# A change to a kernel

A Trainium2 kernel in Tile. Each change is traced through the code before it is run; then its result is given, and at the end why.

## The inputs

From the reference program:

~~~python
D_MODEL = 1024
BATCH = 1
SEQ = 256
DEPTH = 2
N_MIXERS = 3
N_HEADS = 8
HEAD_DIM = D_MODEL // N_HEADS
ROT_DIM = HEAD_DIM // 4
ROPE_THETA = 500000.0
MOBA_BLOCK = 256
MOBA_TOPK = 3
Q_CHUNK = 16
POOL_WINDOWS = (2, 4, 8, 16)
N_POOL_GROUPS = len(POOL_WINDOWS)
POOL_GROUP_DIM = D_MODEL // N_POOL_GROUPS
CONV_WIDTH = 3
D_FF = 4 * D_MODEL
NORM_EPS = 1e-6
NEG_INF = -1e30
DEPTH_2 = 1
N_MEM = 256
SSD_EXPAND = 2
D_INNER = SSD_EXPAND * D_MODEL
SSD_HEAD_DIM = 64
SSD_HEADS = D_INNER // SSD_HEAD_DIM
SSD_GROUPS = 4
SSD_STATE = 128
CONV_WIDTH_2 = 4
SSD_CHUNK = 128
XBC_DIM = D_INNER + 2 * SSD_GROUPS * SSD_STATE
MLA_HEADS = 16
QK_NOPE_DIM = 64
QK_ROPE_DIM = 32
QK_HEAD_DIM = QK_NOPE_DIM + QK_ROPE_DIM
V_HEAD_DIM = 64
Q_LORA_RANK = 384
KV_LORA_RANK = 256
ROPE_THETA_2 = 10000.0
Q_BLOCK = 128
XA_HEADS = 4
XA_HEAD_DIM = D_MODEL // XA_HEADS
N_EXPERT_GROUPS = 4
EXPERTS_PER_GROUP = 8
N_EXPERTS = N_EXPERT_GROUPS * EXPERTS_PER_GROUP
TOP_K = 2
D_EXPERT = 256
def setup_inputs(seed=0):
    out = dict(first_inputs(seed))
    for name, value in second_inputs(seed + 1).items():
        if name != "x":
            out[name + "_2"] = value
    return out
def setup_inputs(seed=0):
    import zlib
    import numpy as np
    out = dict(_drawn_inputs(seed))
    spreads = {}
    factors = {'conv_b_2': 2.972,
     'ssd_norm_2': 3.568,
     'q_a_norm_2': 5.51,
     'kv_a_norm_2': 8.0,
     'norm_xattn_2': 8.0,
     'norm_mem_2': 8.0,
     'norm_moe_2': 3.189,
     'b_router_group_2': 6.037,
     'b_router_expert_2': 7.08,
     'norm_final_2': 2.809}
    for name, (base, spread) in spreads.items():
        noise = np.random.default_rng([zlib.crc32(name.encode()), seed]).standard_normal(out[name].shape)
        drawn = base * np.exp(spread * noise) if base else spread * noise
        out[name] = jnp.asarray(drawn.astype(out[name].dtype))
    for name, factor in factors.items():
        out[name] = (out[name] * factor).astype(out[name].dtype)
    return out
~~~

## The kernel

This version passes the check below. Parts that the changes do not touch are left out, as marked.

~~~python
import heapq
import math
from contextlib import ExitStack
import numpy as np
import concourse.bass as bass
import concourse.bacc as bacc
import concourse.tile as tile
from concourse import mybir
from concourse.bass_utils import run_bass_kernel_spmd as _run
F32 = mybir.dt.float32
F32R = mybir.dt.float32r
BF16 = mybir.dt.bfloat16
I32 = mybir.dt.int32
AF = mybir.ActivationFunctionType
OP = mybir.AluOpType
AX = mybir.AxisListType
PSUM = bass.MemoryType.PSUM
D = 1024
# ... lines 19 to 26 stand in the diff
class Host:
    def __init__(self, inp):
        g = {k: np.asarray(v) for k, v in inp.items() if np.size(v)}
        self.g = g
        wq = g["attn_w_qkv"][0]
        self.qk = np.concatenate([wq[:, m * 1024 + i * 256:m * 1024 + i * 256 + 256] for i in range(4) for m in range(2)],
                                 axis=1)
        win = g["w_in_2"][0]
        self.g1 = np.concatenate([win[:, OFF_QA:OFF_QA + 384], win[:, OFF_DT:OFF_DT + 32],
                                  win[:, OFF_KR:OFF_KR + 32]], axis=1)
        kvb = g["w_kv_b_2"][0].reshape(256, 16, 128)
        self.kvb = np.concatenate([np.concatenate([kvb[:, 4 * i:4 * i + 4, :64].reshape(256, 256),
                                                   kvb[:, 4 * i:4 * i + 4, 64:].reshape(256, 256)], axis=1)
                                   for i in range(4)], axis=1)
        self.router = np.concatenate([g["w_router_group_2"][0], g["w_router_expert_2"][0]], axis=1)
    def chunk(self, key):
# ... lines 43 to 80 left out
        if n == "wo2":
            return _blk(g["w_o_2"][0], a[0], 1, 0, 1024)
        if n == "xk":
            return _blk(g["w_xkv_2"][0], 0, 8, a[0] * 128, a[0] * 128 + 128)
        if n == "xv":
            nn, c = a
            return _blk(g["w_xkv_2"][0], 2 * c, 2, 1024 + nn * 512, 1536 + nn * 512)
        if n == "xq":
# ... lines 89 to 96 stand in the diff
            w = np.concatenate([wg[c * 256:c * 256 + 256], wu[c * 256:c * 256 + 256]], axis=1)
            return _blk(w, 0, 2, 0, 512)
        if n == "ed":
            return _blk(g["w_exp_down_2"][0, a[0]], a[1], 1, 0, 1024)
        raise KeyError(key)
class Consts:
    def __init__(self):
        self.off = {}
        self.parts = []
        self.n = 0
    def add(self, name, arr):
        arr = np.asarray(arr, np.float32)
        self.off[name] = (self.n, arr.shape[1])
        self.parts.append(arr)
        self.n += arr.shape[1]
POOL_W = (2, 4, 8, 16)
def make_consts(inp):
    g = {k: np.asarray(v) for k, v in inp.items() if np.size(v)}
    c = Consts()
    col = lambda v: np.asarray(v).reshape(-1, 128).T
    row = lambda v: np.broadcast_to(np.asarray(v).reshape(1, -1), (128, np.size(v)))
    c.add("cw", g["conv_w_2"][0].reshape(4, 24, 128).transpose(2, 1, 0).reshape(128, 96))
    c.add("cb", col(g["conv_b_2"][0]))
    c.add("dtb", row(g["dt_bias_2"][0]))
    c.add("alog", row(g["a_log_2"][0]))
    c.add("dsk", row(g["d_skip_2"][0]))
    c.add("rb", row(np.concatenate([g["b_router_group_2"][0], g["b_router_expert_2"][0]])))
    f1 = (np.float64(500000.0) ** (-np.arange(0, 32, 2) / 32.0)).astype(np.float32)
# ... lines 125 to 131 stand in the diff
    c.add("iota", row(s.astype(np.float32)))
    c.add("pri", row(np.array([4, 3, 2, 1, 8, 7, 6, 5, 4, 3, 2, 1], np.float32)))
    r64 = np.arange(128)
# ... lines 135 to 137 left out
    return c, np.ascontiguousarray(np.concatenate(c.parts, axis=1))
# ... lines 139 to 166 left out
class Chunk:
    def __init__(self, hi, lo):
        self.hi, self.lo, self.done = hi, lo, False
    def col(self, i, n):
        s = slice(i * n, i * n + n)
        return self.hi[:, s], self.lo[:, s]
class Stream:
    def __init__(self, nc, pool, wd, order):
        self.nc, self.wd, self.order = nc, wd, order
        self.rec = []
# ... lines 177 to 182 stand in the diff
        self.rings[-1][2:] = [0, 0]
    def _slot(self, used, col):
        for r in self.rings:
# ... lines 186 to 220 stand in the diff
            return Chunk(Any(), Any())
# ... lines 222 to 234 stand in the diff
    def spawn(self, gen, delay=0.0):
        h = Handle()
        self.push(self.clk + delay, gen, h)
        if delay <= 0:
            self.pump()
        return h
    def _step(self):
        due, _, gen, h = heapq.heappop(self.heap)
        self.clk = max(self.clk, due)
        try:
# ... lines 245 to 250 stand in the diff
    def wait(self, *hs):
        while not all(h.done for h in hs):
            self._step()
    def main(self, *gens):
# ... lines 255 to 263 stand in the diff
            self.sch.wait(h)
    def tok(self, k, t):
        self._wait(k, t)
        ts = slice(t * 128, t * 128 + 128)
        return self.hi[:, k, ts], self.lo[:, k, ts]
    def all(self, k):
        self._wait(k, 0)
        self._wait(k, 1)
        return self.hi[:, k, :], self.lo[:, k, :]
(R_MIX0, R_MLP0, R_MIX1, R_PSC, R_MLP1, R_FIN, R_MIX2, R_QKV, R_SSD0, R_SSD1, R_XA, R_MEM, R_MOE, R_FIN2) = range(14)
def build(nc, tc, dram, coff, order, dump=None):
    V, A, G, T_ = nc.vector, nc.scalar, nc.gpsimd, nc.tensor
    real = order is not None
    mark = getattr(dump, "mark", lambda n: None) if real else (lambda n: None)
    if real and hasattr(dump, "wrap"):
        T_ = dump.wrap(T_)
    es = ExitStack()
    def pool(name, stack=None):
        cm = tc.tile_pool(name=name, bufs=1, reuse_waits="tile")
        return (stack or es).enter_context(cm)
    sb = pool("sb")
# ... lines 285 to 291 stand in the diff
    def mm(out, a, b, start, stop, n, f32=False):
        T_.matmul(out, a, b, start=start, stop=stop)
        sch.clk += (4 * max(n, 60) if f32 or n < 256 else n) / 2400.0
    def tr(out, in_):
        T_.transpose(out, in_, ident)
        sch.clk += 0.11
    def mm3(out, a, b, n, first, last):
        mm(out, a[0], b[0], first, False, n)
        mm(out, a[0], b[1], False, False, n)
        mm(out, a[1], b[0], False, last, n)
# ... lines 302 to 305 left out
    def load_row(i):
        r = sb.tile([128, D], F32, name="row", bufs=2)
        G.dma_start(r, dram["rows"][i])
        return r
    row0 = sb.tile([128, D], F32, name="row", bufs=2)
    A.dma_start(row0, dram["rows"][R_MIX0])
    cst = sb.tile([128, ncst], F32, name="cst")
# ... lines 313 to 323 stand in the diff
    def a_ps():
        return pp.tile([128, 512], F32, name="psa", bufs=4)
    def acc4():
        return [[a_ps(), a_ps()], [a_ps(), a_ps()]]
    def t2():
        return sb.tile([128, 512], F32, name="t2", bufs=6)
    def small(w=8, nm="sml", b=16):
        return sb.tile([128, w], F32, name=nm, bufs=b)
    HS = [slice(0, 512), slice(512, 1024)]
# ... lines 333 to 348 stand in the diff
            V.tensor_scalar(h, y, y, vh, OP.mult, OP.mult)
            V.tensor_scalar(y, h, 1.5, y, OP.add, OP.mult)
    def transp(src, nk, dst, k0, t):
        p = w_ps()
        for i in range(nk):
            tr(p[:, i * 128:i * 128 + 128], src[:, i * 128:i * 128 + 128])
        pv = p[:, :nk * 128].rearrange("p (k t) -> p k t", k=nk)
        ts = slice(t * 128, t * 128 + 128)
        h = dst.hi[:, k0:k0 + nk, ts]
        A.activation(h, pv, AF.Copy)
        V.tensor_tensor(dst.lo[:, k0:k0 + nk, ts], pv, h.bitcast(F32), op=OP.subtract)
    def split_ps(p, hi, lo):
        A.activation(hi, p, AF.Copy)
        V.tensor_tensor(lo, p, hi.bitcast(F32), op=OP.subtract)
# ... lines 363 to 379 stand in the diff
        for key, kp in keys:
            c = S.get(key, kp * N)
            for t in range(2):
                for i in range(kp):
                    mm3(p[t][:, :N], xt.tok(k + i, t), c.col(i, N), N, k + i == 0, k + i == nk - 1)
                    yield
                if k + kp == nk:
# ... lines 387 to 389 left out
    def proj_feat(keys, nk, xt, evac, halves=False):
        def part(o, c, ks):
            for k in ks:
                w = c.col(k, 128)
                xh, xl = xt.all(k)
# ... lines 395 to 399 left out
        for j in range(0, len(keys), 2):
            if halves and j == 0:
                cs_ = [S.get(keys[i], nk * 128) for i in range(2)]
# ... lines 403 to 416 left out
    def outer(keys, ks, nk, xt, acc):
        for key, k in zip(keys, ks):
            c = S.get(key, 1024)
            for t in range(2):
                for n in range(2):
                    mm3(acc[t][n], xt.tok(k % xt.mod, t), c.col(n, 512), 512, k == 0, k == nk - 1)
# ... lines 423 to 432 stand in the diff
                    yield
                after(t, n)
    use = {}
    def acquire(nm, n):
        while use.get(nm, 0) >= n:
            yield 0.4
        use[nm] = use.get(nm, 0) + 1
# ... lines 440 to 524 left out
    mix = ExitStack()
    mp = pool("mix", mix)
    Rt = [mp.tile([128, 2048], F32R, name="R%d" % i) for i in range(4)]
    k8 = lambda r: r.rearrange("p (k t) -> p k t", t=256)
    X0 = XT(sch, k8(Rt[0]), k8(Rt[1]))
    X2 = XT(sch, k8(Rt[2]), k8(Rt[3]))
    xt1 = ExitStack()
    S.extend(pool("ext1", xt1), 1, 2)
    rs = small(16, "rs", 2)
    def pre_norm(t, n, row, r, fin=None):
        def chain():
            xs = t2()
            V.tensor_tensor(xs, x[:, t, HS[n]], row[:, HS[n]], OP.mult)
# ... lines 538 to 558 stand in the diff
            rope(qk[:, t, :].rearrange("p (h e) -> p h e", e=128)[:, :, 0:32], cs[:, t, 0], 4)
        return f
    def l0_proj(i):
        if i >= 2:
            sch.wait(*hands[i - 2])
        qk = bp.tile([128, 2, 512], F32, name="qk", bufs=2)
        v = bp.tile([128, 2, 256], F32, name="v", bufs=2)
# ... lines 566 to 569 left out
        for h in range(2):
            sl = lambda b, h=h: (lambda t: qk[:, t, b + h * 128:b + h * 128 + 128])
# ... lines 572 to 581 left out
    def l0_wo(c):
        sch.wait(*hands[c])
# ... lines 584 to 590 left out
    def l0_tail(after):
        sch.wait(*hands[3])
# ... lines 593 to 600 left out
    def resid(acc, t, n, scale=None):
        xs = x[:, t, HS[n]]
        if scale is None:
            V.tensor_tensor(xs, acc[t][n], xs, OP.add)
        else:
            V.scalar_tensor_tensor(xs, acc[t][n], scale, xs, OP.mult, OP.add)
# ... lines 607 to 634 left out
        ks = list(range(28, 32))
# ... lines 636 to 645 left out
    band = lp.tile([128, 4 * 384 + 1024], F32, name="band")
# ... lines 647 to 649 left out
    def full_norm(src, row, dst, r, t):
        for n in range(2):
            sq_acc(src(n), 512, r[:, n:n + 1])
        yield 1.2
        rsqrt(r[:, 2:3], r[:, 0:1], D, r[:, 1:2])
        for n in range(2):
            V.scalar_tensor_tensor(dst(n), src(n), r[:, 2:3], row[:, HS[n]], OP.mult, OP.mult)
    def mem_norm(dst, mem, row):
        def chain(t):
            r = small()
            xs = [t2(), t2()]
            yield from full_norm(lambda n: mem[:, t, HS[n]], row, lambda n: xs[n], r, t)
            yield 4.0
            for n in range(2):
                transp(xs[n], 4, dst, n * 4, t)
# ... lines 665 to 690 left out
    def band_mm(t):
        for hf in range(2):
            p = w_ps()
            for i in range(4):
# ... lines 695 to 697 left out
                ks = slice(k * 128, k * 128 + 128)
# ... lines 699 to 708 left out
            hi = X0.hi[:, hf * 4:hf * 4 + 4, ts]
# ... lines 710 to 727 left out
    X0.need = {}
    sch.main(kproj(0))
    sch.wait(xn_h[0])
    sch.main(band_mm(0), kproj(1))
    sch.wait(xn_h[1])
# ... lines 733 to 740 left out
    r4 = small(16, "r4", 1)
    def after_m1(acc, t, n):
        resid(acc, t, n, r3[:, t * 8 + 3:t * 8 + 4])
        o = t * 8
        xs = x[:, t, HS[n]]
        sq_acc(xs, 512, r4[:, o + n:o + n + 1])
        V.tensor_tensor(xs, xs, row_f[:, HS[n]], OP.mult)
        sq_acc(xs, 512, r4[:, o + 2 + n:o + 3 + n])
        if n:
# ... lines 750 to 769 stand in the diff
            if i == 215:
                S.shrink()
            yield
    sch.main(m1())
    pl.close()
    b1.close()
    xt1.close()
# ... lines 777 to 780 left out
    zt = bp.tile([128, 2, 2048], F32, name="zt")
    g1t = bp.tile([128, 2, 448], F32, name="g1t")
# ... lines 783 to 789 left out
    def lora_norm(src, d, row, dst, t):
        def chain():
            r = small()
            sq_acc(src, d, r[:, 0:1])
            yield 1.0
            rsqrt(r[:, 1:2], r[:, 0:1], d)
            xs = t2()[:, :d]
            V.scalar_tensor_tensor(xs, src, r[:, 1:2], row, OP.mult, OP.mult)
            yield 3.5
            transp(xs, d // 128, dst, 0, t)
        dst.need[0, t] = sch.spawn(chain())
# ... lines 801 to 812 left out
    def mla_proj(hg):
        if hg >= 2:
            sch.wait(*mh[hg - 2])
# ... lines 816 to 838 left out
    last = [0.0]
    def mixgen(*parts):
        left = []
# ... lines 842 to 859 left out
        for _ in range(n):
# ... lines 861 to 870 left out
    tri = C("tri")
    def mo_gen():
        for k in range(8):
            sch.wait(*(h for g in mh for i, h in enumerate(mh[g]) if g * 4 + i <= 2 * k + 1))
# ... lines 875 to 893 left out
    ep = pool("s1", s1_)
# ... lines 895 to 901 left out
        A.activation(e, e, AF.Exp, scale=-1.0)
# ... lines 903 to 917 left out
        ones = ep.tile([128, 128], F32, name="ones")
# ... lines 919 to 981 left out
    sch.wait(setup_h, *conv_h.values())
# ... lines 983 to 990 left out
    ep = pool("s2", s2_)
# ... lines 992 to 1038 left out
                st = ep.tile([128, 512], F32, name="st", bufs=1)
# ... lines 1040 to 1092 left out
    def so(g):
        while g not in ssd_h:
            sch._step()
        sch.wait(ssd_h[g])
# ... lines 1097 to 1103 left out
    sch.wait(all_h, *ssd_h.values())
# ... lines 1105 to 1111 left out
    def merge(acc, t, n):
        def chain():
            m = t2()
            V.tensor_tensor(m, acc[t][n], sig[:, t, HS[n]], OP.mult)
            V.tensor_tensor(m, m, ymla[:, t, HS[n]], OP.add)
            yield 2.0
            transp(m, 4, X0, n * 4, t)
        X0.need[n, t] = sch.spawn(chain())
    xa = ExitStack()
    ap_ = pool("xa", xa)
    mem = ap_.tile([128, 2, D], F32, name="mem")
# ... lines 1123 to 1130 left out
    ks = list(range(12, 16))
# ... lines 1132 to 1134 left out
    def after_mix(t, n):
        resid(acc2, t, n)
        if n:
            def chain():
                r = small()
                us = [t2(), t2()]
                yield from full_norm(lambda n: x[:, t, HS[n]], row_x, lambda n: us[n], r, t)
                yield 4.0
                for m in range(2):
                    transp(us[m], 4, X0, m * 4, t)
# ... lines 1145 to 1153 stand in the diff
                c.done = t == 1
        yield from outer_tail([("wo2", k) for k in range(4, 8)], list(range(4, 8)), 8, [X0] * 4, acc2, after_mix)
    new_need = {}
    mem_norm(memT, mem, row_k)
    sch.main(wo2())
    X0.need = new_need
    dmp("x_mix", x)
# ... lines 1161 to 1170 left out
    def xa_head(h):
# ... lines 1172 to 1180 left out
        for t in range(2):
            A.activation(sm[:, t * 256:t * 256 + 256], p[:, t * 256:t * 256 + 256], AF.Exp, bias=nm[:, t:t + 1],
                         scale=1.0 / 16.0, accum_out=nm[:, 2 + t:3 + t])
# ... lines 1184 to 1199 left out
        split_ps(p, X2.hi[:, 2 * h:2 * h + 2, :].rearrange("p k t -> p (k t)"),
                 X2.lo[:, 2 * h:2 * h + 2, :].rearrange("p k t -> p (k t)"))
    mark("xq")
    for h in range(4):
        sch.main(xq_proj(h))
    mark("xo")
    acc3 = acc4()
    for h in range(2):
# ... lines 1208 to 1259 stand in the diff
        V.tensor_tensor(o, o, C("pri", po, po + w).unsqueeze(1).to_broadcast([128, 2, w]), OP.mult)
        b = e2(1)
# ... lines 1262 to 1300 stand in the diff
    ein = e2(8)
    em = ep.tile([128, 2, 4, 8], F32, name="em")
    V.tensor_tensor(em, lg[:, :, 4:36].rearrange("p t (g e) -> p t g e", g=4), og.unsqueeze(3).to_broadcast([128, 2, 4, 8]),
                    OP.mult)
    V.tensor_reduce(ein, em.rearrange("p t g e -> p t e g"), AX.X, OP.add)
    m1_ = e2(1)
    V.tensor_reduce(m1_, ein, AX.X, OP.max)
    o1 = first_hot(ein, m1_, 8, 4)
# ... lines 1309 to 1313 left out
    dd = e2(1)
    V.tensor_tensor(dd, m2_, m1_, OP.subtract)
    A.activation(dd, dd, AF.Exp)
    s1 = e2(1)
    V.tensor_single_scalar(s1, dd, 1.0, OP.add)
    V.reciprocal(s1, s1)
# ... lines 1320 to 1330 stand in the diff
    V.tensor_single_scalar(cn[:, 4:8], cn[:, 0:4], 128.5, OP.is_gt)
    V.tensor_reduce(cn[:, 0:1], cn[:, 4:8], AX.X, OP.add)
    V.tensor_tensor(cn[:, 4:8], cn[:, 4:8], C("pgrp"), OP.mult)
# ... lines 1334 to 1353 stand in the diff
        ah = ep.tile([128, 2, 128], F32R, name="ah", bufs=2)
        al = ep.tile([128, 2, 128], F32R, name="al", bufs=2)
        split_ps(q[:, 0:256].rearrange("p (k t) -> p k t", k=2), ah, al)
        out.extend([ah, al])
    def gate_up(p, c, ck, xh):
        for i in range(2):
            mm3(p, xh(2 * c + i), ck.col(i, 512), 512, c + i == 0, c == 3 and i == 1)
# ... lines 1361 to 1367 stand in the diff
            yl = ep.tile([128, 512], F32R, name="yl", bufs=2)
# ... lines 1369 to 1413 stand in the diff
    sch.wait(*(st["s", g] for g in range(4)))
    dmp("x_moe", x)
    mark("if")
    rc = nc.values_load(cni[0:1, 0:1], min_val=0, max_val=1)
# ... lines 1418 to 1427 stand in the diff
            raw = sb.tile([128, CH], F32, name="raw", bufs=RB)
            hi = sb.tile([128, CH], F32R, name="whi", bufs=HB)
            lo = sb.tile([128, CH], F32R, name="wlo", bufs=HB)
            nc.sync.dma_start(raw, dram["wex"][bass.ds(rg, 1), off].rearrange("a p n -> p (a n)") if real else 0)
            A.activation(hi, raw, AF.Copy)
            V.tensor_tensor(lo, raw, hi.bitcast(F32), op=OP.subtract)
            return Chunk(hi, lo)
# ... lines 1435 to 1463 stand in the diff
    moe = [("gu", e, i) if i < 4 else ("ed", e, i - 4) for e in range(32) for i in range(6)]
    lay = [(k, w) for k, w in rec if k[0] not in ("gu", "ed")] + [(k, 1024) for k in moe]
    offs, parts, o = {}, [], 0
    for key, w in lay:
        a = np.ascontiguousarray(h.chunk(key))
        assert a.shape == (128, w), (key, a.shape, w)
        parts.append(a.reshape(-1))
        offs[key] = o
        o += a.size
    order = [(k, w, offs[k]) for k, w in rec]
    assert sorted(offs) == sorted(k for k, _ in rec)
    exo = offs["gu", 0, 0]
    wst = np.concatenate(parts)
    tm = lambda a: np.ascontiguousarray(np.asarray(a).reshape(2, 128, -1).transpose(1, 0, 2))
    pos = np.stack([np.asarray(g["positions"])[0].reshape(2, 128), np.asarray(g["positions_2"])[0].reshape(2, 128)], axis=1)
    pos = np.ascontiguousarray(pos.reshape(4, 128).T).astype(np.int32)
    vecs = [g["norm_mix"][0], g["norm_mlp"][0], g["norm_mix"][1], g["pool_scale"][0], g["norm_mlp"][1], g["norm_final"],
            g["norm_mix_2"][0], np.concatenate([g["q_a_norm_2"][0], g["kv_a_norm_2"][0], np.zeros(384, np.float32)]),
            g["ssd_norm_2"][0, :1024], g["ssd_norm_2"][0, 1024:], g["norm_xattn_2"][0], g["norm_mem_2"][0],
# ... lines 1483 to 1489 stand in the diff
    nc = bacc.Bacc("TRN2", target_bir_lowering=False, num_devices=1)
    dram = {}
    for k, a in arrays.items():
        dram[k] = nc.dram_tensor(k + "_d", a.shape, mybir.dt.from_np(a.dtype), kind="ExternalInput").ap()
    dram["wex"] = dram["wst"][exo:].rearrange("(g n p c) -> g n p c", g=4, n=48, p=128)
    dram["kts"] = nc.dram_tensor("kts_d", (128, 2048), F32, kind="Internal").ap()
    dram["out"] = nc.dram_tensor("out_d", (256, D), F32, kind="ExternalOutput").ap()
# ... lines 1497 to 1500 left out
~~~

## The check

Each version is built for the chip and then run in the instruction-level simulator with its race detector on. The run must end, and the outputs must be finite and agree with the reference within bounds. A version can fail by a data race, a semaphore race, a deadlock, NaN or inf, wrong values, a read of memory that it has not written, or a refusal by the build. The simulator fills memory that was never written with NaN and refuses most reads of bytes that still belong to an earlier tile. Tile gives a tile its slot at its first write; tiles of one tag take their slots in the order in which the code first writes them, while other ready work may be reordered; a deadlock over slots is found when the kernel is built.

## Change 1, to the kernel above

~~~diff
--- before.py
+++ after.py
@@ -19,8 +19,10 @@
 NB = -float(2.0 ** 100)
 EPS = 1e-6
 CH = 1024
-RB = 6
-HB = 5
+RB = 4
+HB = 6
+PACE = 1.1
+SLACK = 2.5
 def _blk(w, r0, nr, c0, c1):
     return w[r0 * 128:(r0 + nr) * 128, c0:c1].reshape(nr, 128, c1 - c0).transpose(1, 0, 2).reshape(128, -1)
 OFF_Z, OFF_XBC, OFF_DT, OFF_QA, OFF_CKV, OFF_KR, OFF_GS, OFF_GM = 0, 2048, 5120, 5152, 5536, 5792, 5824, 6848
@@ -89,8 +91,6 @@
             return _blk(g["w_xq_2"][0], 0, 8, a[0] * 128, a[0] * 128 + 128)
         if n == "xo":
             return _blk(g["w_xo_2"][0], a[0], 1, 0, 1024)
-        if n == "rt":
-            return _blk(self.router, 0, 8, 0, 36)
         if n == "gu":
             e, c = a
             wg, wu = g["w_exp_gate_2"][0, e], g["w_exp_up_2"][0, e]
@@ -125,7 +125,6 @@
     f2 = (np.float64(10000.0) ** (-np.arange(16) / 16.0)).astype(np.float32)
     c.add("freq", row(np.concatenate([f1, f2])))
     s = np.arange(128)
-    c.add("id", np.eye(128))
     causal = np.where(s[None, :] <= s[:, None], 0.0, NB)
     c.add("mask", np.concatenate([causal, np.zeros((128, 128)), causal], axis=1))
     c.add("tri", (s[:, None] <= s[None, :]).astype(np.float32))
@@ -177,6 +176,8 @@
         self.rings = [[pool, "", RB, HB]]
         self.raw, self.live = [], []
         self.di = self.si = self.ui = 0
+        self.due = 0.0
+        self.pace, self.slack = PACE, SLACK
     def extend(self, pool, rb, hb):
         self.rings.append([pool, "x", rb, hb])
     def shrink(self):
@@ -186,35 +187,36 @@
             if sum(1 for u in used if u is r) < r[col]:
                 return r
         return None
-    def fill(self):
-        if self.order is None:
-            return
-        n = len(self.order)
-        while True:
-            moved = False
-            r = self._slot([u for _, u in self.raw], 2) if self.di < n else None
-            if r is not None:
-                _, w, o = self.order[self.di]
-                t = r[0].tile([128, CH], F32, name="raw" + r[1], bufs=r[2])
-                self.nc.sync.dma_start(t[:, :w], self.wd[o:o + 128 * w].rearrange("(p n) -> p n", p=128))
-                self.raw.append((t, r))
-                self.di += 1
-                moved = True
-            while self.live and self.live[0][0].done:
-                self.live.pop(0)
-            r = self._slot([u for _, u, _ in self.live], 3) if self.raw else None
-            if r is not None:
-                w = self.order[self.si][1]
-                t, _ = self.raw.pop(0)
-                hi = r[0].tile([128, CH], F32R, name="whi" + r[1], bufs=r[3])
-                lo = r[0].tile([128, CH], F32R, name="wlo" + r[1], bufs=r[3])
-                self.nc.scalar.activation(hi[:, :w], t[:, :w], AF.Copy)
-                self.nc.vector.tensor_tensor(lo[:, :w], t[:, :w], hi[:, :w].bitcast(F32), op=OP.subtract)
-                self.live.append((Chunk(hi[:, :w], lo[:, :w]), r, self.si))
-                self.si += 1
-                moved = True
-            if not moved:
+    def _dmas(self):
+        while self.di < len(self.order):
+            r = self._slot([u for _, u in self.raw], 2)
+            if r is None:
                 return
+            _, w, o = self.order[self.di]
+            t = r[0].tile([128, CH], F32, name="raw" + r[1], bufs=r[2])
+            self.nc.sync.dma_start(t[:, :w], self.wd[o:o + 128 * w].rearrange("(p n) -> p n", p=128))
+            self.raw.append((t, r))
+            self.di += 1
+    def split(self):
+        while self.live and self.live[0][0].done:
+            self.live.pop(0)
+        r = self._slot([u for _, u, _ in self.live], 3)
+        if r is None or self.si == len(self.order):
+            return False
+        self._dmas()
+        w = self.order[self.si][1]
+        t, _ = self.raw.pop(0)
+        hi = r[0].tile([128, CH], F32R, name="whi" + r[1], bufs=r[3])
+        lo = r[0].tile([128, CH], F32R, name="wlo" + r[1], bufs=r[3])
+        self.nc.scalar.activation(hi[:, :w], t[:, :w], AF.Copy)
+        self.nc.vector.tensor_tensor(lo[:, :w], t[:, :w], hi[:, :w].bitcast(F32), op=OP.subtract)
+        self.live.append((Chunk(hi[:, :w], lo[:, :w]), r, self.si))
+        self.si += 1
+        self._dmas()
+        return True
+    def trickle(self, clk):
+        while self.order is not None and clk >= self.due and self.split():
+            self.due = max(self.due, clk - self.slack) + self.pace
     def get(self, key, w):
         if self.order is None:
             self.rec.append((key, w))
@@ -222,13 +224,14 @@
         i = self.ui
         assert self.order[i][:2] == (key, w), (self.order[i], key, w)
         self.ui += 1
-        self.fill()
+        while self.si <= i:
+            assert self.split()
         return next(c for c, _, k in self.live if k == i)
 class Handle:
     done = False
 class Sched:
-    def __init__(self):
-        self.clk, self.heap, self.seq = 0.0, [], 0
+    def __init__(self, stream):
+        self.clk, self.heap, self.seq, self.stream = 0.0, [], 0, stream
     def push(self, due, gen, h):
         self.seq += 1
         heapq.heappush(self.heap, (due, self.seq, gen, h))
@@ -245,6 +248,7 @@
             self.push(self.clk + next(gen), gen, h)
         except StopIteration:
             h.done = True
+        self.stream.trickle(self.clk)
     def pump(self):
         while self.heap and self.heap[0][0] <= self.clk:
             self._step()
@@ -255,9 +259,10 @@
         for g in gens:
             for _ in g:
                 self.pump()
+                self.stream.trickle(self.clk)
 class XT:
     def __init__(self, sch, hi, lo, mod=8):
-        self.sch, self.hi, self.lo, self.mod, self.need = sch, hi, lo, mod, {}
+        self.sch, self.hi, self.lo, self.mod, self.need, self.rms = sch, hi, lo, mod, {}, {}
     def _wait(self, k, t):
         h = self.need.get((k // 4, t))
         if h is not None and not h.done:
@@ -285,7 +290,7 @@
     pp = es.enter_context(tc.tile_pool(name="pp", bufs=1, space=PSUM))
     es.enter_context(tc.manual_schedule())
     S = Stream(nc, sb, dram["wst"], order)
-    sch = Sched()
+    sch = Sched(S)
     def dmp(name, ap):
         if dump is not None and real:
             dump(nc, name, ap)
@@ -313,11 +318,14 @@
     A.dma_start(cst, dram["cst"])
     posi = sb.tile([128, 4], I32, name="posi")
     A.dma_start(posi, dram["pos"])
-    S.fill()
+    if real:
+        S._dmas()
     def C(name, a=0, b=None):
         o, n = coff[name]
         return cst[:, o + a:o + (n if b is None else b)]
-    ident = C("id")
+    ident = sb.tile([128, 128], F32, name="ident")
+    G.memset(ident, 1.0)
+    G.affine_select(ident, ident, pattern=[[-1, 128]], compare_op=OP.is_equal, fill=0.0, base=0, channel_multiplier=1)
     identb = sb.tile([128, 128], BF16, name="identb")
     def w_ps():
         return pp.tile([128, 512], F32, name="psw", bufs=4)
@@ -333,16 +341,13 @@
     def sq_acc(src, d, out):
         jk = sb.tile([128, 512], BF16, name="jk", bufs=1)
         A.activation(jk[:, :d], src, AF.Square, accum_out=out)
-    def rsqrt(y, ss, d, ss2=None, mul=None):
+    def rsqrt(y, ss, d, ss2=None, eps=EPS):
         w = small()
         v, vh, h = w[:, 0:1], w[:, 1:2], w[:, 2:3]
         if ss2 is not None:
             V.tensor_tensor(v, ss, ss2, OP.add)
             ss = v
-        if mul is not None:
-            V.tensor_tensor(v, ss, mul, OP.mult)
-            ss = v
-        V.tensor_scalar(v, ss, 1.0 / d, EPS, OP.mult, OP.add)
+        V.tensor_scalar(v, ss, 1.0 / d, eps, OP.mult, OP.add)
         V.tensor_single_scalar(vh, v, -0.5, OP.mult)
         V.tensor_scalar(y.bitcast(I32), v.bitcast(I32), -0.5, float(0x5F3759DF), OP.mult, OP.add)
         for _ in range(3):
@@ -363,17 +368,18 @@
     def proj_tok(keys, nk, N, xt, evac, bank=None, tfirst=False):
         p = [(bank or a_ps)(), (bank or a_ps)()]
         if tfirst:
-            cs_ = [(S.get(key, kp * N), kp) for key, kp in keys]
+            cs_ = []
             for t in range(2):
                 k = 0
-                for c, kp in cs_:
+                for j, (key, kp) in enumerate(keys):
+                    if t == 0:
+                        cs_.append(S.get(key, kp * N))
+                    c = cs_[j]
                     for i in range(kp):
                         mm3(p[t][:, :N], xt.tok(k, t), c.col(i, N), N, k == 0, k == nk - 1)
                         k += 1
                         yield
                     c.done = t == 1
-                    if t:
-                        S.fill()
                 evac(t, p[t][:, :N])
             return
         k = 0
@@ -423,10 +429,13 @@
                     yield
             c.done = True
     def outer_tail(keys, ks, nk, xts, acc, after):
-        cs_ = [S.get(key, 1024) for key in keys]
+        cs_ = []
         for t in range(2):
             for n in range(2):
-                for c, k, xt in zip(cs_, ks, xts):
+                for j, (k, xt) in enumerate(zip(ks, xts)):
+                    if len(cs_) == j:
+                        cs_.append(S.get(keys[j], 1024))
+                    c = cs_[j]
                     mm3(acc[t][n], xt.tok(k % xt.mod, t), c.col(n, 512), 512, k == 0, k == nk - 1)
                     if t and n:
                         c.done = True
@@ -538,21 +547,26 @@
             sq_acc(x[:, t, HS[n]], 512, r[:, t * 8 + n:t * 8 + n + 1])
             yield 1.5
             transp(xs, 4, X0, n * 4, t)
-            if n:
-                rsqrt(r[:, t * 8 + 2:t * 8 + 3], r[:, t * 8:t * 8 + 1], D, r[:, t * 8 + 1:t * 8 + 2])
-                V.tensor_tensor(r[:, t * 8 + 3:t * 8 + 4], r[:, t * 8 + 2:t * 8 + 3], r[:, t * 8 + 2:t * 8 + 3], OP.mult)
+        def rchain():
+            rsqrt(r[:, t * 8 + 2:t * 8 + 3], r[:, t * 8:t * 8 + 1], D, r[:, t * 8 + 1:t * 8 + 2])
+            V.tensor_tensor(r[:, t * 8 + 3:t * 8 + 4], r[:, t * 8 + 2:t * 8 + 3], r[:, t * 8 + 2:t * 8 + 3], OP.mult)
+            return
+            yield
         X0.need[n, t] = sch.spawn(chain())
+        if n:
+            X0.rms[t] = sch.spawn(rchain(), 4.5 if t else 7.5)
     mark("start")
-    V.tensor_copy(identb, ident)
     for t in range(2):
         for n in range(2):
             pre_norm(t, n, row0, rs)
+    V.tensor_copy(identb, ident)
     r0 = rs
     b1 = ExitStack()
     bp = pool("att", b1)
     heads, hands = {}, {}
     def qk_ev(i, qk):
         def f(t, p):
+            sch.wait(X0.rms[t])
             A.activation(qk[:, t, :], p, AF.Copy, scale=r0[:, t * 8 + 2:t * 8 + 3])
             if i == 0 and t == 0:
                 rope_tables(bp)
@@ -750,20 +764,26 @@
             def chain():
                 yield 1.2
                 c = lambda i: r4[:, o + i:o + i + 1]
-                rsqrt(c(4), c(0), D, c(1))
-                V.tensor_tensor(c(5), c(4), c(4), OP.mult)
-                rsqrt(c(6), c(2), D, c(3), c(5))
-                V.tensor_tensor(c(7), c(4), c(6), OP.mult)
+                V.tensor_tensor(c(5), c(0), c(1), OP.add)
+                V.tensor_scalar(c(6), c(5), EPS, D * EPS * EPS, OP.mult, OP.add)
+                V.scalar_tensor_tensor(c(6), c(2), c(6), c(3), OP.add, OP.add)
+                rsqrt(c(7), c(6), D, eps=0.0)
                 us = []
                 for m in range(2):
                     u = t2()
                     V.scalar_tensor_tensor(u, x[:, t, HS[m]], c(7), row_x[:, HS[m]], OP.mult, OP.mult)
                     us.append(u)
-                yield 5.0
+                yield 3.5
                 for m in range(2):
                     transp(us[m], 4, X0, m * 4, t)
+            def rchain():
+                c = lambda i: r4[:, o + i:o + i + 1]
+                rsqrt(c(4), c(5), D)
                 V.tensor_scalar(x[:, t, :], x[:, t, :], c(4), None, OP.mult)
+                return
+                yield
             h = sch.spawn(chain())
+            sch.spawn(rchain(), 14.0)
             X0.need[0, t] = X0.need[1, t] = h
     def m1():
         for i, _ in enumerate(mlp(1, after_m1)):
@@ -1145,9 +1165,12 @@
             h = sch.spawn(chain())
             new_need[0, t] = new_need[1, t] = h
     def wo2():
-        cs_ = [S.get(("wo2", k), 1024) for k in range(4)]
+        cs_ = []
         for t in range(2):
-            for k, c in enumerate(cs_):
+            for k in range(4):
+                if t == 0:
+                    cs_.append(S.get(("wo2", k), 1024))
+                c = cs_[k]
                 for n in range(2):
                     mm3(acc2[t][n], X0.tok(k, t), c.col(n, 512), 512, k == 0, False)
                     yield
@@ -1208,52 +1231,60 @@
         sch.wait(b2h[h])
         sch.main(outer([("xo", 2 * h), ("xo", 2 * h + 1)], [2 * h, 2 * h + 1], 8, X2, acc3))
     sch.wait(b2h[2], b2h[3])
-    sch.main(outer_tail([("xo", k) for k in range(4, 8)], list(range(4, 8)), 8, [X2] * 4, acc3,
-                        lambda t, n: resid(acc3, t, n)))
+    row_e = load_row(R_MOE)
+    th, tl_ = [r.rearrange("p (t d) -> p t d", t=2) for r in Rt[0:2]]
+    tTf = zt[:, :, 0:1024].rearrange("p t (k f) -> p t k f", k=8)
+    rw = g1t[:, 0, 0:288]
+    G.dma_start(rw, dram["rw"])
+    lg = sb.tile([128, 2, 36], F32, name="lg")
+    cin = sb.tile([128, 2, 9], F32, name="cin")
+    re = small(16, "rs", 2)
+    lg_h = {}
+    def route_pre(t, n):
+        resid(acc3, t, n)
+        def chain():
+            xs = t2()
+            V.tensor_tensor(xs, x[:, t, HS[n]], row_e[:, HS[n]], OP.mult)
+            sq_acc(x[:, t, HS[n]], 512, re[:, t * 8 + n:t * 8 + n + 1])
+            yield 1.5
+            p = w_ps()
+            for i in range(4):
+                tr(p[:, i * 128:i * 128 + 128], xs[:, i * 128:i * 128 + 128])
+            A.copy(tTf[:, t, n * 4:n * 4 + 4, :], p.rearrange("p (k t) -> p k t", k=4))
+            if n:
+                rsqrt(cin[:, t, 8:9], re[:, t * 8:t * 8 + 1], D, re[:, t * 8 + 1:t * 8 + 2])
+            A.activation(th[:, t, HS[n]], xs, AF.Copy)
+            V.tensor_tensor(tl_[:, t, HS[n]], xs, th[:, t, HS[n]].bitcast(F32), op=OP.subtract)
+            if n:
+                yield 1.0
+                q = w_ps()
+                for k in range(8):
+                    mm(q[:, 0:36], tTf[:, t, k, :], rw[:, k * 36:k * 36 + 36], k == 0, k == 7, 36, True)
+                V.scalar_tensor_tensor(lg[:, t, :], q[:, 0:36], cin[:, t, 8:9], C("rb"), OP.mult, OP.add)
+        lg_h[t, n] = sch.spawn(chain())
+    mark("xotail")
+    S.due = 1e9
+    sch.main(outer_tail([("xo", k) for k in range(4, 8)], list(range(4, 8)), 8, [X2] * 4, acc3, route_pre))
+    mark("route")
+    sch.wait(*lg_h.values())
     dmp("x_xa", x)
     xa.close()
     b2.close()
-    mix.close()
-    mark("route")
     me = ExitStack()
     ep = pool("me", me)
     S.extend(ep, 6, 1)
-    rows = load_row(R_MOE)
-    th = ep.tile([128, 2, D], F32R, name="th")
-    tl_ = ep.tile([128, 2, D], F32R, name="tl_")
-    xg = XT(sch, ep.tile([128, 8, 512], F32R, name="xgh"), ep.tile([128, 8, 512], F32R, name="xgl"))
-    tT = XT(sch, xg.hi[:, :, 0:256], xg.lo[:, :, 0:256])
-    lg = ep.tile([128, 2, 36], F32, name="lg")
-    rt = S.get(("rt",), 288)
-    S.fill()
-    for t in range(2):
-        r = small()
-        xs = [t2(), t2()]
-        for _ in full_norm(lambda n: x[:, t, HS[n]], rows, lambda n: xs[n], r, t):
-            pass
-        for n in range(2):
-            transp(xs[n], 4, tT, n * 4, t)
-            A.activation(th[:, t, HS[n]], xs[n], AF.Copy)
-            V.tensor_tensor(tl_[:, t, HS[n]], xs[n], th[:, t, HS[n]].bitcast(F32), op=OP.subtract)
-    p = w_ps()
-    for t in range(2):
-        for k in range(8):
-            mm3(p[:, t * 36:t * 36 + 36], tT.tok(k, t), rt.col(k, 36), 36, k == 0, k == 7)
-    rt.done = True
-    V.tensor_tensor(lg, p[:, 0:72].rearrange("p (t e) -> p t e", t=2), C("rb").unsqueeze(1).to_broadcast([128, 2, 36]), OP.add)
-    dmp("lg", lg)
+    if real:
+        S._dmas()
     cnt = [0]
     def e2(w):
         cnt[0] += 1
         return ep.tile([128, 2, w], F32, name="r%d" % cnt[0])
     def bc2(ap, w):
         return ap.to_broadcast([128, 2, w])
-    gl = lg[:, :, 0:4]
-    m = e2(1)
-    V.tensor_reduce(m, gl, AX.X, OP.max)
-    eg = e2(4)
-    V.tensor_tensor(eg, gl, bc2(m, 4), OP.subtract)
-    A.activation(eg, eg, AF.Exp)
+    stri = ep.tile([128, 128], F32, name="stri")
+    G.tensor_tensor(stri, C("tri"), ident, OP.subtract)
+    ones = ep.tile([128, 128], F32, name="ones2")
+    G.memset(ones, 1.0)
     def first_hot(src, mx, w, po):
         o = e2(w)
         V.tensor_tensor(o, src, bc2(mx, w), OP.is_equal)
@@ -1262,39 +1293,48 @@
         V.tensor_reduce(b, o, AX.X, OP.max)
         V.tensor_tensor(o, o, bc2(b, w), OP.is_equal)
         return o
+    gl = lg[:, :, 0:4]
+    m = e2(1)
+    V.tensor_reduce(m, gl, AX.X, OP.max)
     og = first_hot(gl, m, 4, 0)
     pos = w_ps()
-    stri = ep.tile([128, 128], F32, name="stri")
-    V.tensor_tensor(stri, C("tri"), ident, OP.subtract)
-    ones = ep.tile([128, 128], F32, name="ones2")
-    V.memset(ones, 1.0)
     mm(pos[:, 0:4], stri, og[:, 0, :], True, True, 4, True)
     mm(pos[:, 4:8], ones, og[:, 0, :], True, False, 4, True)
     mm(pos[:, 4:8], stri, og[:, 1, :], False, True, 4, True)
     mm(pos[:, 8:12], ones, og[:, 0, :], True, False, 4, True)
     mm(pos[:, 8:12], ones, og[:, 1, :], False, True, 4, True)
-    pm = e2(4)
-    slot = e2(1)
-    V.tensor_tensor(pm, pos[:, 0:8].rearrange("p (t g) -> p t g", t=2), og, OP.mult)
-    V.tensor_reduce(slot, pm, AX.X, OP.add)
+    off = e2(4)
+    V.tensor_scalar(off, og, 1024.0, -1024.0, OP.mult, OP.add)
+    eg = e2(4)
+    V.tensor_tensor(eg, gl, bc2(m, 4), OP.subtract)
+    A.activation(eg, eg, AF.Exp)
+    sg = e2(4)
+    V.tensor_tensor(sg, pos[:, 0:8].rearrange("p (t g) -> p t g", t=2), og, OP.mult)
+    V.tensor_tensor(sg, sg, off, OP.add)
     sel = ep.tile([128, 2, 512], F32R, name="sel")
     for t in range(2):
-        for g in range(4):
-            V.tensor_scalar(sel[:, t, g * 128:g * 128 + 128], C("iota"), slot[:, t, :], og[:, t, g:g + 1],
-                            OP.is_equal, OP.mult)
+        V.tensor_tensor(sel[:, t, :].rearrange("p (g j) -> p g j", g=4),
+                        C("iota").unsqueeze(1).to_broadcast([128, 4, 128]),
+                        sg[:, t, :].unsqueeze(2).to_broadcast([128, 4, 128]), OP.is_equal)
     mark("gather")
-    def gather(sl, w, dst):
+    xgh = [Rt[2].rearrange("p (k s) -> p k s", k=4), ep.tile([128, 4, 512], F32R, name="xgh")]
+    xgl = [Rt[3].rearrange("p (k s) -> p k s", k=4), ep.tile([128, 4, 512], F32R, name="xgl")]
+    def xg(k, a, w):
+        return xgh[k // 4][:, k % 4, a:a + w], xgl[k // 4][:, k % 4, a:a + w]
+    S.due, S.pace, S.slack = sch.clk, 1.0, 0.0
+    def gather(sl, w):
         for k in range(8):
+            S.trickle(sch.clk)
             ks = slice(k * 128, k * 128 + 128)
-            for src, d, eng in ((th, dst.hi, A), (tl_, dst.lo, V)):
+            for src, d, eng in zip((th, tl_), xg(k, 0, w), (A, V)):
                 p = w_ps()
                 for t in range(2):
                     mm(p[:, :w], src[:, t, ks], sl[:, t, :w], t == 0, t == 1, w)
                 if eng is A:
-                    A.copy(d[:, k, :w], p[:, :w])
+                    A.copy(d, p[:, :w])
                 else:
-                    V.tensor_copy(d[:, k, :w], p[:, :w])
-    gather(sel, 512, xg)
+                    V.tensor_copy(d, p[:, :w])
+    gather(sel, 512)
     gw = e2(1)
     V.tensor_reduce(gw, eg, AX.X, OP.add)
     V.reciprocal(gw, gw)
@@ -1320,11 +1360,11 @@
     V.tensor_tensor(s1, s1, gw, OP.mult)
     s2 = e2(1)
     V.tensor_tensor(s2, s1, dd, OP.mult)
-    cin = e2(8)
+    c8 = e2(8)
     ct = e2(8)
-    V.tensor_tensor(cin, o1, bc2(s1, 8), OP.mult)
+    V.tensor_tensor(c8, o1, bc2(s1, 8), OP.mult)
     V.tensor_tensor(ct, o2, bc2(s2, 8), OP.mult)
-    V.tensor_tensor(cin, cin, ct, OP.add)
+    V.tensor_tensor(cin[:, :, 0:8], c8, ct, OP.add)
     cn = ep.tile([128, 8], F32, name="cn")
     cni = ep.tile([128, 2], I32, name="cni")
     V.tensor_copy(cn[:, 0:4], pos[:, 8:12])
@@ -1334,20 +1374,21 @@
     V.tensor_reduce(cn[:, 1:2], cn[:, 4:8], AX.X, OP.add)
     V.tensor_copy(cni, cn[:, 0:2])
     selT = ep.tile([128, 4, 256], F32R, name="selT")
-    cS = ep.tile([128, 4, 8], F32, name="cS")
+    cS = ep.tile([128, 4, 9], F32, name="cS")
     def slots(sl, g):
         p = w_ps()
         for t in range(2):
             tr(p[:, t * 128:t * 128 + 128], sl[:, t, :].bitcast(F32))
         for t in range(2):
-            mm(p[:, 256:264], sl[:, t, :].bitcast(F32), cin[:, t, :], t == 0, t == 1, 8, True)
+            mm(p[:, 256:265], sl[:, t, :].bitcast(F32), cin[:, t, :], t == 0, t == 1, 9, True)
         A.copy(selT[:, g, :], p[:, 0:256])
-        A.copy(cS[:, g, :], p[:, 256:264])
-    def act_chain(p, comb, out):
+        A.copy(cS[:, g, 8:9], p[:, 264:265])
+        V.tensor_scalar(cS[:, g, 0:8], p[:, 256:264], cS[:, g, 8:9], None, OP.mult)
+    def act_chain(p, comb, rms, out):
         s = ep.tile([128, 256], F32, name="es", bufs=2)
-        A.activation(s, p[:, 0:256], AF.Silu)
+        A.activation(s, p[:, 0:256], AF.Silu, scale=rms)
         V.scalar_tensor_tensor(s, p[:, 256:512], comb, s, OP.mult, OP.mult)
-        yield 1.5
+        yield 2.6
         q = w_ps()
         for k in range(2):
             tr(q[:, k * 128:k * 128 + 128], s[:, k * 128:k * 128 + 128])
@@ -1361,7 +1402,7 @@
     def down(yac, a, k, ck, first, last):
         for n in range(2):
             mm3(yac[n], (a[0][:, k, :], a[1][:, k, :]), ck.col(n, 512), 512, first and k == 0, last and k == 1)
-    def scatter(yac, sT):
+    def scatter(yac, sT, after=None):
         sp = []
         for n in range(2):
             yh = ep.tile([128, 512], F32R, name="yh", bufs=2)
@@ -1369,45 +1410,65 @@
             split_ps(yac[n], yh, yl)
             sp.append((yh, yl))
         yield 1.5
-        for n in range(2):
-            for t in range(2):
+        for t in range(2):
+            for n in range(2):
                 p = w_ps()
                 ts = slice(t * 128, t * 128 + 128)
                 mm(p, sT[:, ts], sp[n][0], True, False, 512)
                 mm(p, sT[:, ts], sp[n][1], False, True, 512)
                 xs = x[:, t, HS[n]]
                 V.tensor_tensor(xs, p, xs, OP.add)
-            yield 0.3
+                if after is not None:
+                    after(t, n)
+                yield 0.6
+    row_o = load_row(R_FIN2)
+    fo = [ep.tile([128, D], F32, name="fo%d" % t) for t in range(2)]
+    rf = small(16, "rs", 2)
+    def after_moe(t, n):
+        o = fo[t][:, HS[n]]
+        sq_acc(x[:, t, HS[n]], 512, rf[:, t * 8 + n:t * 8 + n + 1])
+        G.tensor_tensor(o, x[:, t, HS[n]], row_o[:, HS[n]], OP.mult)
+        if n:
+            r = rf[:, t * 8 + 2:t * 8 + 3]
+            rsqrt(r, rf[:, t * 8:t * 8 + 1], D, rf[:, t * 8 + 1:t * 8 + 2])
+            A.activation(fo[t][:, HS[0]], fo[t][:, HS[0]], AF.Copy, scale=r)
+            V.tensor_scalar(o, o, r, None, OP.mult)
+            nc.sync.dma_start(dram["out"][t * 128:t * 128 + 128, :], fo[t])
     mark("experts")
+    S.pace = 0.0
     st = {}
     def expert(e):
         g = e // 8
         if e % 8 == 0:
             st["y", g] = [a_ps(), a_ps()]
         p = w_ps()
-        xh = lambda k: (xg.hi[:, k, g * 128:g * 128 + 128], xg.lo[:, k, g * 128:g * 128 + 128])
+        xh = lambda k: xg(k, g * 128, 128)
         for c in range(4):
             ck = S.get(("gu", e, c), 1024)
             gate_up(p, c, ck, xh)
             ck.done = True
             yield
-            if c == 2 and e:
+            if c == 3 and e:
                 finish(e - 1)
                 yield
         a = []
-        st["a", e] = (a, sch.spawn(act_chain(p, cS[:, g, e % 8:e % 8 + 1], a)))
+        if e < 4:
+            slots(sel[:, :, e * 128:e * 128 + 128], e)
+        st["a", e] = (a, sch.spawn(act_chain(p, cS[:, g, e % 8:e % 8 + 1], cS[:, g, 8:9], a)))
     def finish(e):
         g = e // 8
         a, h = st.pop(("a", e))
         sch.wait(h)
-        for k in range(2):
-            ck = S.get(("ed", e, k), 1024)
-            down(st["y", g], a, k, ck, e % 8 == 0, e % 8 == 7)
-            ck.done = True
-        if e % 8 == 7:
-            st["s", g] = sch.spawn(scatter(st.pop(("y", g)), selT[:, g, :]))
-    for g in range(4):
-        slots(sel[:, :, g * 128:g * 128 + 128], g)
+        cks = []
+        first, last = e % 8 == 0, e % 8 == 7
+        for n, k in ([(0, 0), (0, 1), (1, 0), (1, 1)] if last else [(0, 0), (1, 0), (0, 1), (1, 1)]):
+            if len(cks) == k:
+                cks.append(S.get(("ed", e, k), 1024))
+            mm3(st["y", g][n], (a[0][:, k, :], a[1][:, k, :]), cks[k].col(n, 512), 512, first and k == 0, last and k == 1)
+            cks[k].done = n == 1
+        if last:
+            st["s", g] = sch.spawn(scatter(st.pop(("y", g)), selT[:, g, :], after_moe if g == 3 else None),
+                                   0.0 if g == 3 else 2.0)
     for e in range(32):
         sch.main(expert(e))
     finish(31)
@@ -1418,10 +1479,12 @@
     rg = nc.values_load(cni[0:1, 1:2], min_val=0, max_val=3)
     with tc.If(rc > 0):
         sel2 = sel[:, :, 0:128]
+        slot = e2(1)
+        V.tensor_reduce(slot, sg, AX.X, OP.max)
         for t in range(2):
             V.tensor_single_scalar(slot[:, t, :], slot[:, t, :], -128.0, OP.add)
             V.tensor_scalar(sel2[:, t, :], C("iota"), slot[:, t, :], None, OP.is_equal)
-        gather(sel2, 128, xg)
+        gather(sel2, 128)
         slots(sel2, 0)
         yac = [a_ps(), a_ps()]
         def dyn(off):
@@ -1435,29 +1498,21 @@
         for e in range(8):
             p = w_ps()
             for c in range(4):
-                gate_up(p, c, dyn(e * 6 + c), lambda k: (xg.hi[:, k, 0:128], xg.lo[:, k, 0:128]))
+                gate_up(p, c, dyn(e * 6 + c), lambda k: xg(k, 0, 128))
             a = []
-            for _ in act_chain(p, cS[:, 0, e:e + 1], a):
+            for _ in act_chain(p, cS[:, 0, e:e + 1], cS[:, 0, 8:9], a):
                 pass
             for k in range(2):
                 down(yac, a, k, dyn(e * 6 + 4 + k), e == 0, e == 7)
-        for _ in scatter(yac, selT[:, 0, :]):
+        for _ in scatter(yac, selT[:, 0, :], after_moe):
             pass
-    mark("final")
-    gr = load_row(R_FIN2)
-    for t in range(2):
-        r = small()
-        o = [t2(), t2()]
-        for _ in full_norm(lambda n: x[:, t, HS[n]], gr, lambda n: o[n], r, t):
-            pass
-        for n in range(2):
-            nc.sync.dma_start(dram["out"][t * 128:t * 128 + 128, HS[n]], o[n])
     me.close()
+    mix.close()
     es.close()
     return S
 def prepare(inputs):
     c, cst = make_consts(inputs)
-    rec = build(Any(), Any(), {k: Any() for k in ("wst", "cst", "x", "pos", "band", "rows", "mem", "wex", "out", "kts")},
+    rec = build(Any(), Any(), {k: Any() for k in ("wst", "cst", "x", "pos", "band", "rows", "mem", "wex", "out", "kts", "rw")},
                 c.off, None).rec
     h = Host(inputs)
     g = h.g
@@ -1483,7 +1538,8 @@
             g["norm_moe_2"][0], g["norm_final_2"]]
     rows = np.stack([np.broadcast_to(np.asarray(v).reshape(1, D), (128, D)) for v in vecs])
     arrays = {"wst": wst, "cst": cst, "x": tm(g["x"]), "pos": pos, "band": make_band(),
-              "rows": np.ascontiguousarray(rows), "mem": tm(g["mem_2"])}
+              "rows": np.ascontiguousarray(rows), "mem": tm(g["mem_2"]),
+              "rw": np.ascontiguousarray(_blk(h.router, 0, 8, 0, 36))}
     return c, order, exo, arrays
 def kernel(**inputs):
     c, order, exo, arrays = prepare(inputs)
~~~

### Trace

1. The diff in order.
- Constants: `RB` 6→4, `HB` 5→6, `PACE`, `SLACK`.
- The "rt" chunk and the "id" constant go.
- Stream: `fill` becomes `_dmas`, `split`, `trickle`; `get` forces splits. Sched calls `trickle`.
- `ident` is a tile built on GpSimd. `rsqrt` takes `eps`.
- `proj_tok`, `outer_tail`, `wo2` fetch weights lazily.
- `pre_norm` gains `rchain` and `X0.rms`. `after_m1` algebra is folded; the scaling of `x` comes 14 later.
- Routing moves into `route_pre`, using `Rt[0:2]`, `zt`, `g1t`; `mix.close()` moves to the end.
- `xg` is half in `Rt[2]`, `Rt[3]`, half in `ep`. `sel` is built from `sg`; `cin`, `cS` get a ninth column.
- `act_chain`, `finish`, `scatter` change; `fo` and `after_moe` replace the final norm. The `If` branch reuses them. `rw` is a new DRAM input.

2. Stream. Can `assert self.split()` in `get` find no slot? While `si <= i`, every live chunk has an index below i, so it has been handed out already. The front is popped when done. `outer_tail` holds at most four, `wo2` four, and `wo2` marks `c.done = t == 1` before the tail starts. Six main slots hold that. `_dmas` runs before `raw.pop(0)`, and a raw slot is free whenever `raw` is empty. In the dry pass `order is None` makes `trickle` stop and `get` return early. How many keys the `tfirst` callers pass is in lines left out.

3. `S.due = 1e9` before the `xo` tail: does it starve that tail? `get` splits regardless of `due`, and `S.due` is reset to `sch.clk` at the gather. With `pace` 0.0 the `while` in `trickle` ends when `split` returns False for lack of a slot. That closes.

4. `ident`: `G.memset` then `affine_select` with channel multiplier 1 and pattern step -1 keeps p == j, hence an identity. Both write SBUF on GpSimd. `identb` is copied later, and no printed line reads it before that copy.

5. `pre_norm`. Does a reader of column 2 come before `rchain`? `qk_ev` calls `sch.wait(X0.rms[t])` before reading `r0`. `rchain` reads columns 0 and 1; both `sq_acc` are emitted when the zero-delay chains are pumped, before the delayed one. Other readers of these columns are left out.

6. `after_m1` algebra. The wanted factor is r4/sqrt(r4²·S2/D + eps) = 1/sqrt((S2 + eps·ss + D·eps²)/D). The code forms c(6) = ss·EPS + D·EPS², then (c(2) + c(6)) + c(3), and `rsqrt` with `eps=0.0`. That agrees. The chain reads `x` at 1.2 and `rchain` rescales it at 14.0; the next printed reader of `x` is `after_mix`, after the projections.

7. `route_pre`. `th`, `tl_` overlay X0, whose last printed readers are the xq projections; the tail reads `X2`. `tTf` overlays `zt` (F32) and `rw` overlays `g1t`, both written before the fp32 matmuls read them. `sch.wait(*lg_h.values())` precedes `b2.close()`. `lg` = q·rms + bias equals the old normalised logits because the row scale commutes with the matmul.

8. Slots. `off` is 0 for the chosen group and -1024 otherwise, so `sg` equals the position or at most a negative number; `iota` runs 0..127, so the one-hot matches. In the `If`, the maximum of `sg` is the position. `cS` columns 0..7 carry comb·rms and column 8 carries rms, so `AF.Silu` with `scale=rms` and the product with comb·rms equal the old form. Empty slots give zeros. Expert e < 4 fills group e before any expert of that group reads `cS`.

9. `finish` order. Non-last: (0,0),(1,0),(0,1),(1,1); last: (0,0),(0,1),(1,0),(1,1). Each bank sees k = 0 with start and k = 1 with stop. `cks[k].done` is set at n = 1 in both. `after_moe` in the `If` rewrites `fo` and the output after `x` changes; Tile tracks those overlaps.

10. Space during the experts, since `mix` now stays open under `me`. Lower bound per partition, main pool: raw 4×4096 = 16384; whi and wlo 6×8192 = 49152; x 8192; row 2×4096 = 8192; t2 6×2048 = 12288; jk 1024; cst at least 96+24+96+36+32+384+128+128+12 = 936 columns = 3744; ident 512; identb 256. Sum 99744. `mix`: 4×8192 = 32768.

11. `me` pool: rawx 6×4096 = 24576; whix and wlox 8192; stri and ones2 1024; xgh and xgl 16384; sel 4096; selT 4096; es 2048; ah and al 4096; yh and yl 8192; fo 8192. Sum 80896.

12. Total: 99744 + 32768 + 80896 = 213408 bytes, before `sml` (512), `lg` (288), `cin`, `em` (256), `cS`, the many `e2` tiles and the `rs` tiles, about 2 KiB more. The Trainium skill's SBUF page gives 224 KiB active less a 16 KiB descriptor scratch, about 208 KiB = 212992 bytes. Do other lines close the gap? `shrink` zeroes only the ext1 ring; `xa`, `b2`, `xt1` are closed and not counted; `Rt` is needed by `gather`, so `mix` is open. The constructor printed, `bacc.Bacc("TRN2", ...)`, changes no scratch.

13. Cross-check on the earlier version: th, tl_ 16384 and xg 32768 in `me`, no `mix`, no `fo`. The change takes out 16384 + 16384 and adds 32768 + 8192, a net 8192. The earlier sum is then about 207 thousand bytes, which fits; the new one is about 215.5 thousand, roughly 2.5 KiB over.

14. Weighing: the traced dataflow closes, and its riskiest reads are the delayed `rchain` results. The printed tile sizes exceed the usable partition while `me` is open over `mix`, and this does not depend on a schedule. The forecast is that the build refuses for space. The main doubt is that the limit is stated only approximately and `x` is allocated in an unseen line.

Verdict before the run: the build refuses it (chance of passing: 40 in 100).

### Result

The version was refused by the build.

~~~text
ValueError: Not enough space for pool "me" with 80.3125 kb per partition, max_allocated=0 in MemoryType.SB. There was 74.53125 kb per partition left
  Pool allocated at kernel.py:288
  line 1554, in kernel: build(nc, tc, dram, c.off, order)
  line 1511, in build: es.close()
~~~

## Trying a fix

Steps 10 to 13 found it: "mix" stays open under "me". The message puts "me" at 80.3125 kb against 74.53125 left, 5.78125 kb over. `S.extend(ep, 6, 1)` reserves 24 kb for prefetch; two fewer raw buffers free 8 kb, one only 4, and no computed tile changes.

~~~diff
--- before.py
+++ after.py
@@ -1273,5 +1273,5 @@
     me = ExitStack()
     ep = pool("me", me)
-    S.extend(ep, 6, 1)
+    S.extend(ep, 4, 1)
     if real:
         S._dmas()
~~~

"me" falls to 72.3125 kb, which leaves about 2.2 kb. `_slot` counts against the ring's own number, and each `raw` is popped and read before its slot is refilled, so eight raw buffers in both rings cannot block `split`. The risk is a fault the refusal hid: an unseen reader of the delayed `rchain` columns, slot order around `finish`, or the repeated output write in the `If`. The traced dataflow closes, so passing is likelier. Chance of passing: 80 in 100.

The patched version passed the check.

The run confirms that the shortage is gone and that none of the risks named in the forecast stops the check; the patched version was not run on a chip. The patch cures the fault for the check, with the routing reuse, the open `mix` and `fo` all kept. It gives up two of the six `rawx` buffers, so DMAs can run less far ahead. The two `fo` tiles, also 8192 bytes, were another place to save.

## Why change 1 failed

The rule is that a pool must fit beside every pool still open around it. Before the change `mix.close()` stood before `me` was opened, and that protected `me`. Moving `th`, `tl_` and half of the gathered operands into `Rt` pays back exactly the 32768 bytes that `mix` now holds. The two new `fo` tiles are what goes over: without their 8192 bytes `me` would fit with 2272 to spare; `RB` and `HB` cancel each other at 8192 bytes.

On a chip. The build refuses this version, so no program exists and nothing reaches a chip.

The trace in hindsight. The forecast was right. Steps 10 to 13 decided it, and step 13's net growth of 8192 holds. Step 11's 80896 bytes is a sound lower bound; the message gives 82240.

False: step 13, "roughly 2.5 KiB over"; the message gives 5920 bytes, about 5.8 KiB. Against the 212992 bytes of step 12, its sums of about 207 and 215.5 thousand are each low by more than 3 thousand. Step 9, "Each bank sees k = 0 with start and k = 1 with stop"; the flags are `first and k == 0, last and k == 1`, so start comes only at e % 8 == 0 and stop only at e % 8 == 7, over a group of eight experts.

Step 2 on `tfirst` callers, step 5 on other readers and step 7 on X0's last readers rest on left-out lines; the patched version passed with all of them unchanged. The refusal settles the doubt about the limit in step 14.

To carry over. When a change keeps a pool open longer so that its tiles can be reused, add its bytes to every pool opened beneath it and set them against what was moved out. Then check whether the other new tiles still fit in the remainder.
